# A change to a kernel

A Trainium2 kernel in Tile. Each change is traced through the code before it is run; then its result is given, and at the end why.

## The inputs

From the reference program:

~~~python
D_MODEL = 2048
BATCH = 1
SEQ = 256
DEPTH = 1
DEC_BATCH = 8
DEC_SEQ = 4
PAST_LEN = 2048
PAGE_SIZE = 128
N_RET_HEADS = 8
RET_DK = D_MODEL // N_RET_HEADS
RET_DV = 2 * RET_DK
D_RET_QK = N_RET_HEADS * RET_DK
D_RET_V = N_RET_HEADS * RET_DV
RET_CHUNK = 128
ROPE_BASE = 10000.0
D_CONV = D_MODEL
CONV_W = 3
D_FF = 5632
FFN_CONV_W = 3
EPS = 1e-6
D_IN = 2 * D_RET_QK + 2 * D_RET_V + 3 * D_CONV + 2 * D_MODEL
kernel_name = "retnet_shortconv_convffn_hybrid_step"
_drawn_inputs = setup_inputs
def setup_inputs(seed: int = 0) -> dict:
    key = jax.random.key(seed)
    ks = jax.random.split(key, 20)
    f32 = jnp.float32
    def nrm(k, shape, scale):
        return jax.random.normal(k, shape, f32) * scale
    def gain(k, n):
        return 1.0 + 0.1 * jax.random.normal(k, (DEPTH, n), f32)
    return {
        "x_prompt": nrm(ks[0], (BATCH, SEQ, D_MODEL), 1.0),
        "x_sample": nrm(ks[1], (DEC_BATCH, DEC_SEQ, D_MODEL), 1.0),
        "state_ret": nrm(ks[2], (DEPTH, DEC_BATCH, N_RET_HEADS, RET_DK, RET_DV), 0.05),
        "state_conv": nrm(ks[3], (DEPTH, DEC_BATCH, CONV_W - 1, D_CONV), 1.0),
        "state_ffn": nrm(ks[4], (DEPTH, DEC_BATCH, FFN_CONV_W - 1, D_FF), 1.0),
        "g_pre_mix": gain(ks[5], D_MODEL),
        "w_in": nrm(ks[6], (DEPTH, D_MODEL, D_IN), D_MODEL ** -0.5),
        "conv_w": nrm(ks[7], (DEPTH, CONV_W, D_CONV), CONV_W ** -0.5),
        "p_ret": nrm(ks[8], (DEPTH, D_RET_V, D_MODEL), D_RET_V ** -0.5),
        "p_conv": nrm(ks[9], (DEPTH, D_CONV, D_MODEL), D_CONV ** -0.5),
        "w_o": nrm(ks[10], (DEPTH, D_MODEL, D_MODEL), D_MODEL ** -0.5),
        "g_post_mix": gain(ks[11], D_MODEL),
        "g_pre_ffn": gain(ks[12], D_MODEL),
        "w_up": nrm(ks[13], (DEPTH, D_MODEL, D_FF), D_MODEL ** -0.5),
        "w_gate": nrm(ks[14], (DEPTH, D_MODEL, D_FF), D_MODEL ** -0.5),
        "ffn_conv_w": nrm(ks[15], (DEPTH, FFN_CONV_W, D_FF), FFN_CONV_W ** -0.5),
        "ffn_conv_b": nrm(ks[16], (DEPTH, D_FF), 0.02),
        "w_down": nrm(ks[17], (DEPTH, D_FF, D_MODEL), D_FF ** -0.5),
        "g_post_ffn": gain(ks[18], D_MODEL),
    }
def setup_inputs(seed=0):
    import zlib
    import numpy as np
    out = dict(_drawn_inputs(seed))
    spreads = {}
    factors = {'ffn_conv_b': 4.895}
    for name, (base, spread) in spreads.items():
        noise = np.random.default_rng([zlib.crc32(name.encode()), seed]).standard_normal(out[name].shape)
        drawn = base * np.exp(spread * noise) if base else spread * noise
        out[name] = __import__('jax').numpy.asarray(drawn.astype(out[name].dtype))
    for name, factor in factors.items():
        out[name] = (out[name] * factor).astype(out[name].dtype)
    return out
~~~

## The kernel

This version passes the check below. Parts that the changes do not touch are left out, as marked.

~~~python
import math
from contextlib import ExitStack
import numpy as np
import concourse.bass as bass
import concourse.tile as tile
from concourse import mybir
from concourse.masks import make_identity
from concourse._compat import with_exitstack
F32 = mybir.dt.float32
F32R = mybir.dt.float32r
AF = mybir.ActivationFunctionType
ALU = mybir.AluOpType
PSUM = bass.MemoryType.PSUM
P = 128
D_MODEL = 2048
SEQ = 256
DEC_B = 8
DEC_T = 4
PAST = 2048
NS = DEC_B * DEC_T
N = SEQ + NS
H = 8
DK = 256
DV = 512
D_FF = 5632
EPS = 1e-6
KT = D_MODEL // P
NF = D_FF // P
FH = NF // 2
NST = 5
J = 4
G2 = DEC_B // J
LAG = 2
PADW = 2 + SEQ + DEC_B * (DEC_T + 2)
CW = PADW - 2
LOG_G = np.log1p(-np.exp2(np.float32(-5.0) - np.arange(H, dtype=np.float32))).astype(np.float32)
def _exp32(x):
    return np.exp(x.astype(np.float64)).astype(np.float32)
G_STEP = _exp32(LOG_G * np.float32(DEC_T))
LINE = 128
class Pool:
    def __init__(self, pool):
        self.pool = pool
    def tile(self, shape, dtype, **kw):
        n = math.prod(shape[1:])
        each = LINE // 4
        if n % each == 0:
            return self.pool.tile(shape, dtype, **kw)
        t = self.pool.tile([shape[0], -(-n // each) * each], dtype, **kw)[:, :n]
        if len(shape) == 2:
            return t
        axes = " ".join(f"d{i}" for i in range(1, len(shape)))
        return t.rearrange(f"p ({axes}) -> p {axes}", **{f"d{i}": shape[i] for i in range(2, len(shape))})
@with_exitstack
def tile_hybrid_step(ctx: ExitStack, tc: tile.TileContext, a, o):
    nc = tc.nc
    V, S, G, T = nc.vector, nc.scalar, nc.gpsimd, nc.tensor
    cp = Pool(ctx.enter_context(tc.tile_pool(name="cp", bufs=1)))
    top = ctx.enter_context(tc.tile_pool(name="top", bufs=1, side="right"))
    top.tile([P, 24], F32, name="spare")
    wp = Pool(ctx.enter_context(tc.tile_pool(name="wp", bufs=3)))
    ps = ctx.enter_context(tc.tile_pool(name="ps", bufs=3, space=PSUM))
    def psum(tag, name):
        return ps.tile([P, 512], F32, tag=tag, name=name, bufs=3 if tag == "acc" else 5)
    def const(name, shape):
        t = cp.tile(shape, F32, name=name)
        nc.sync.dma_start(out=t, in_=a[name])
        return t
    n_unit = [0]
    def wunit(src, pieces, step=1024):
        u = n_unit[0]
        n_unit[0] += 1
        raw = wp.tile([P, 2048], F32, tag="raw", name=f"raw{u}")
        nc.sync.dma_start(out=raw[:, : sum(pieces)], in_=src)
        parts = []
        at = 0
        for i, n in enumerate(pieces):
            wh = wp.tile([P, 1024], F32R, tag="wh", name=f"wh{u}_{i}")
            wl = wp.tile([P, 1024], F32R, tag="wl", name=f"wl{u}_{i}")
            for c in range(0, n, step):
                to, of = slice(c, min(c + step, n)), slice(at + c, at + min(c + step, n))
                S.copy(wh[:, to], raw[:, of])
                V.tensor_tensor(out=wl[:, to], in0=raw[:, of], in1=wh[:, to].bitcast(F32), op=ALU.subtract)
            at += n
            parts += [(wh[:, c : c + P], wl[:, c : c + P]) for c in range(0, n, P)]
        return parts
    HALVES = (1024, 1024)
    def mm3(out, lh, ll, rh, rl, first, last):
        T.matmul(out, lh, rh, start=first, stop=False)
        T.matmul(out, lh, rl, start=False, stop=False)
        T.matmul(out, ll, rh, start=False, stop=last)
    def gemm(out, parts, ops):
        n = len(parts)
        for i, ((wh, wl), x) in enumerate(zip(parts, ops, strict=True)):
            mm3(out, wh, wl, x[:, 0, :], x[:, 1, :], i == 0, i == n - 1)
    def split(op, src, scale=None):
        if scale is None:
            S.copy(op[:, 0, :], src)
            V.tensor_tensor(out=op[:, 1, :], in0=src, in1=op[:, 0, :].bitcast(F32), op=ALU.subtract)
        else:
            S.mul(op[:, 0, :], src, scale)
            V.scalar_tensor_tensor(
                out=op[:, 1, :], in0=src, scalar=scale, in1=op[:, 0, :].bitcast(F32),
                op0=ALU.mult, op1=ALU.subtract,
            )
    def samp(t):
        return t.rearrange("p (b t) -> p b t", t=DEC_T)
    ident = cp.tile([P, P], F32, name="ident")
    make_identity(nc, ident)
    ones = cp.tile([P, P], F32, name="ones")
    V.memset(ones, 1.0)
    mhalf = cp.tile([P, 4], F32, name="mhalf")
    V.memset(mhalf, -0.5)
    def rstd_rows(sums, cols, rows, width, name):
        t = cp.tile([P, 4], F32, tag="rs", name=f"rs_{name}", bufs=4)
        r = cp.tile([P, 4], F32, tag="rr", name=f"rr_{name}", bufs=4)
        V.tensor_scalar(
            out=t[:rows, :cols], in0=sums, scalar1=1.0 / width, scalar2=EPS, op0=ALU.mult, op1=ALU.add
        )
        G.tensor_tensor(out=r[:rows, :cols], in0=t[:rows, :cols], in1=mhalf[:rows, :cols], op=ALU.pow)
        return r
    mean = cp.tile([P, 1], F32, name="mean")
    V.memset(mean, 1.0 / D_MODEL)
    LAST = N - P
    CHUNKS = ((0, 0, P, 0), (1, P, P, 0), (2, LAST, NS, P - NS))
    def rstd_tokens(sq, name):
        st = psum("r", f"st_{name}")
        for c, at, _, _ in CHUNKS:
            T.matmul(st[:, c : c + 1], sq[:, at : at + P], mean, start=True, stop=True)
        tt = cp.tile([P, 3], F32, tag="stt", name=f"stt_{name}", bufs=2)
        V.tensor_scalar(out=tt, in0=st[:, 0:3], scalar1=EPS, scalar2=None, op0=ALU.add)
        r = cp.tile([P, 3], F32, tag="str", name=f"str_{name}", bufs=2)
        G.tensor_tensor(out=r, in0=tt, in1=mhalf[:, 0:3], op=ALU.pow)
        return r
    def rstd_bcast(r, name):
        dg = cp.tile([P, N], F32, tag="stdg", name=f"stdg_{name}")
        rb = psum("r", f"strb_{name}")
        for c, _, n, skip in CHUNKS:
            to = slice(P * c, P * c + n)
            V.tensor_scalar(out=dg[:, to], in0=ident[:, skip:], scalar1=r[:, c : c + 1],
                            scalar2=None, op0=ALU.mult)
            T.matmul(rb[:, to], ones, dg[:, to], start=True, stop=True)
        return rb[:, :N]
    hstack = ExitStack()
    hp = Pool(hstack.enter_context(tc.tile_pool(name="hp", bufs=1)))
    hops = [hp.tile([P, 2, N], F32R, name=f"hop{k}") for k in range(KT)]
    acca = [hp.tile([P, N], F32, name=f"acca{k}") for k in range(KT)]
    rstd1 = hp.tile([P, N], F32, name="rstd1")
    warm = cp.tile([P, 4], F32, name="warm")
# ... lines 150 to 153 left out
    with tc.tile_pool(name="xp", bufs=1) as xpool:
        xp = Pool(xpool)
        FIRST = (0, 1, 16)
        xt = xp.tile([P, KT, N], F32, name="xt")
        raws = [xp.tile([P, 2048], F32, name=f"raw_s{u}") for u in FIRST]
        whs = [xp.tile([P, 2048], F32R, name=f"wh_s{u}") for u in FIRST]
        wls = [xp.tile([P, 2048], F32R, name=f"wl_s{u}") for u in FIRST]
# ... lines 161 to 167 left out
        for k0, k1 in pieces:
# ... lines 169 to 175 left out
            for i, raw in enumerate(raws):
                S.copy(whs[i][:, w], raw[:, w])
                V.tensor_tensor(out=wls[i][:, w], in0=raw[:, w], in1=whs[i][:, w].bitcast(F32),
                                op=ALU.subtract)
                for k in range(k0, k1):
                    c = slice(P * k, P * k + P)
                    mm3(accs[i][:, :N], whs[i][:, c], wls[i][:, c], hops[k][:, 0, :], hops[k][:, 1, :],
                        k == 0, k == KT - 1)
        for i, u in enumerate(FIRST):
            pre[u] = accs[i]
        for k0, k1 in pieces[1:]:
            if k0 == 2:
                k0 = 0
            sq = xp.tile([P, 4, N], F32, tag="sq", name=f"sq{k0}", bufs=1)
            S.square(sq, xt[:, k0:k1, :])
            for j in range(4):
                if k0 == 0 and j == 0:
                    G.tensor_copy(out=sq_acc, in_=sq[:, 0, :])
                else:
                    G.tensor_tensor(out=sq_acc, in0=sq_acc, in1=sq[:, j, :], op=ALU.add)
    def project(col, name):
        if col in pre:
            return pre.pop(col)
        parts = wunit(a["w_in"][col], HALVES)
        acc = psum("acc", name)
        gemm(acc[:, :N], parts, hops)
        return acc
    r1 = rstd_tokens(sq_acc, "n1")
    pre[17] = project(17, "a_s17")
    S.copy(rstd1, rstd_bcast(r1, "n1"))
    spstack = ExitStack()
    sp = Pool(spstack.enter_context(tc.tile_pool(name="sp", bufs=1, side="right")))
    astack = ExitStack()
    ap_ = Pool(astack.enter_context(tc.tile_pool(name="ap", bufs=1)))
    bmask = sp.tile([P, DEC_B], F32, name="bmask")
    nc.sync.dma_start(out=bmask, in_=a["bmask"])
    qpad = sp.tile([P, 2, G2, J, 32], F32, name="qpad")
    V.memset(qpad, 0.0)
    spad = sp.tile([P, P], F32R, name="spad")
    V.memset(spad.bitcast(F32), 0.0)
    def rows(t):
        return t.rearrange("p (j x) -> p j x", j=J)[:, :, : G2 * DEC_T].rearrange("p j (g t) -> p g j t", g=G2)
    def toks(t):
        return t.rearrange("p (g j t) -> p g j t", g=G2, j=J)
    sel = sp.tile([P, NS], F32, name="sel")
    V.tensor_copy(out=toks(sel), in_=rows(ident))
    cos = ap_.tile([P, N], F32, name="cos")
    sin = ap_.tile([P, N], F32, name="sin")
    nc.sync.dma_start(out=cos, in_=a["cos"])
    nc.sync.dma_start(out=sin, in_=a["sin"])
    kdec = ap_.tile([P, H, 3], F32, name="kdec")
    nc.sync.dma_start(out=kdec, in_=a["kdec"])
    qdec = ap_.tile([P, H, NS], F32, name="qdec")
    nc.sync.dma_start(out=qdec, in_=a["qdec"])
    V.tensor_tensor(out=cos, in0=cos, in1=rstd1, op=ALU.mult)
    V.tensor_tensor(out=sin, in0=sin, in1=rstd1, op=ALU.mult)
    class Head:
        pass
    def qk_unit(hd, s, j):
        h = hd.h
        if s == 0 and j == 0:
            hd.rot = ap_.tile([P, 4, N], F32, tag="rot", name=f"rot{h}")
        if j == 0:
            hd.raw = ap_.tile([P, 2, N], F32, tag="rt", name=f"qk{h}_{s}", bufs=3)
        raw = hd.raw
        acc = project((0, 16)[s] + 2 * h + j, f"a_qk{h}_{s}{j}")
        S.copy(raw[:, j, :], acc[:, :N])
        if j == 0:
            return
        tmp = ap_.tile([P, 2, N], F32, tag="rt", name=f"rt{h}_{s}", bufs=3)
        V.tensor_tensor(out=tmp[:, 0, :], in0=raw[:, 1, :], in1=sin, op=ALU.mult)
        V.tensor_tensor(out=tmp[:, 1, :], in0=raw[:, 0, :], in1=sin, op=ALU.mult)
        dst = hd.rot[:, 2 * s : 2 * s + 2, :]
        V.tensor_tensor(out=dst, in0=raw, in1=cos.unsqueeze(1).to_broadcast([P, 2, N]), op=ALU.mult)
        V.tensor_tensor(out=dst[:, 0, :], in0=dst[:, 0, :], in1=tmp[:, 0, :], op=ALU.subtract)
        V.tensor_tensor(out=dst[:, 1, :], in0=dst[:, 1, :], in1=tmp[:, 1, :], op=ALU.add)
    def qk_split(hd):
        h, rot = hd.h, hd.rot
        hd.qkh = ap_.tile([P, 4, SEQ], F32R, tag="ph", name=f"qkh{h}")
        hd.qkl = ap_.tile([P, 4, SEQ], F32R, tag="pl", name=f"qkl{h}")
        S.copy(hd.qkh, rot[:, :, :SEQ])
        V.tensor_tensor(out=hd.qkl, in0=rot[:, :, :SEQ], in1=hd.qkh.bitcast(F32), op=ALU.subtract)
        hd.krep = ap_.tile([P, 2, 4, NS], F32, tag="krep", name=f"krep{h}")
        S.copy(hd.krep, rot[:, 2:4, SEQ:].unsqueeze(2).to_broadcast([P, 2, 4, NS]))
    def v_unit(hd, e):
        if e == 0:
            hd.vT = ap_.tile([P, 4, SEQ + 4 * NS], F32, tag="vT", name=f"vT{hd.h}")
        acc = project(32 + 4 * hd.h + e, f"a_v{hd.h}_{e}")
        V.tensor_tensor(out=hd.vT[:, e, :SEQ], in0=acc[:, :SEQ], in1=rstd1[:, :SEQ], op=ALU.mult)
        V.tensor_tensor(
            out=hd.vT[:, e, SEQ:].rearrange("p (r n) -> p r n", r=4),
            in0=acc[:, SEQ:N].unsqueeze(1).to_broadcast([P, 4, NS]),
            in1=rstd1[:, SEQ:N].unsqueeze(1).to_broadcast([P, 4, NS]), op=ALU.mult,
        )
    def g_unit(hd, e):
        h = hd.h
        acc = project(64 + 4 * h + e, f"a_g{h}_{e}")
        gr = ap_.tile([P, N], F32, tag="gr", name=f"gr{h}_{e}")
        V.tensor_tensor(out=gr, in0=acc[:, :N], in1=rstd1, op=ALU.mult)
        th = ap_.tile([P, N], F32, tag="th", name=f"th{h}_{e}")
        S.activation(th, gr, AF.Tanh, scale=0.5)
        sge = sp.tile([P, N], F32, tag="sg", name=f"sg{h}_{e}", bufs=4)
        V.scalar_tensor_tensor(out=sge, in0=th, scalar=1.0, in1=gr, op0=ALU.add, op1=ALU.mult)
        hd.sg.append(sge)
    def scores(hd):
        h, qkh, qkl, rot = hd.h, hd.qkh, hd.qkl, hd.rot
        mask = ap_.tile([P, N], F32, tag="mask", name=f"mask{h}")
        nc.sync.dma_start(out=mask, in_=a["mask"][h])
        sc0 = psum("r", f"sc0_{h}")
        for dt in range(2):
            mm3(sc0[:, :SEQ], qkh[:, 2 + dt, :P], qkl[:, 2 + dt, :P], qkh[:, dt, :], qkl[:, dt, :],
                dt == 0, dt == 1)
        sc1 = psum("r", f"sc1_{h}")
# ... lines 289 to 295 left out
        sm = ap_.tile([P, 3 * P], F32, tag="sm", name=f"sm{h}")
        V.tensor_tensor(out=sm[:, :SEQ], in0=sc0[:, :SEQ], in1=mask[:, :SEQ], op=ALU.mult)
        V.tensor_tensor(out=sm[:, SEQ:], in0=sc1[:, :P], in1=mask[:, :P], op=ALU.mult)
        sms = ap_.tile([P, NS], F32, tag="sms", name=f"sms{h}")
        V.tensor_tensor(out=sms, in0=scs[:, :NS], in1=mask[:, SEQ:], op=ALU.mult)
        hd.smh = ap_.tile([P, 3 * P], F32R, tag="smh", name=f"smh{h}")
        hd.sml = ap_.tile([P, 3 * P], F32R, tag="sml", name=f"sml{h}")
        S.copy(hd.smh, sm)
        V.tensor_tensor(out=hd.sml, in0=sm, in1=hd.smh.bitcast(F32), op=ALU.subtract)
# ... lines 305 to 309 left out
    def q_pad(hd):
        h, rot = hd.h, hd.rot
        for g in range(G2):
            at = J * DEC_T * g
            V.tensor_tensor(
                out=qpad[:, :, g, :, DEC_T * g : DEC_T * g + DEC_T],
                in0=rot[:, 0:2, SEQ + at : SEQ + at + J * DEC_T].rearrange("p d (j t) -> p d j t", j=J),
                in1=qdec[:, h, at : at + J * DEC_T].rearrange("p (j t) -> p j t", j=J)
                .unsqueeze(1).to_broadcast([P, 2, J, DEC_T]), op=ALU.mult,
            )
    def v_trans(hd):
        h = hd.h
        hd.vh = ap_.tile([P, 2, DV], F32R, tag="ph", name=f"vh{h}")
        hd.vl = ap_.tile([P, 2, DV], F32R, tag="pl", name=f"vl{h}")
        hd.vs = sp.tile([P, DV], F32R, tag="vs", name=f"vs{h}")
        for c in range(3):
            tp = psum("r", f"tv{h}_{c}")
            for e in range(4):
                T.transpose(tp[:, P * e : P * e + P], hd.vT[:, e, P * c : P * c + P], ident)
            if c < 2:
                S.copy(hd.vh[:, c, :], tp)
                V.tensor_tensor(out=hd.vl[:, c, :], in0=tp, in1=hd.vh[:, c, :].bitcast(F32),
                                op=ALU.subtract)
            else:
                S.copy(hd.vs, tp)
                V.tensor_tensor(out=hd.vs[64:, :], in0=tp[64:, :], in1=hd.vs[64:, :].bitcast(F32),
                                op=ALU.subtract)
    def k_trans(hd):
        h = hd.h
        hd.kh = ap_.tile([P, 2, DK], F32R, tag="kh", name=f"kh{h}")
        hd.kl = ap_.tile([P, 2, DK], F32R, tag="kl", name=f"kl{h}")
        hd.ks = sp.tile([P, DK], F32R, tag="ks", name=f"ks{h}")
        for c in range(3):
            tp = psum("r", f"tk{h}_{c}")
            for dt in range(2):
                src = hd.rot[:, 2 + dt, P * c : P * c + P] if c < 2 else hd.krep[:, dt].rearrange("p r n -> p (r n)")
                T.transpose(tp[:, P * dt : P * dt + P], src, ident)
            dec = kdec[:, h, c : c + 1]
            if c < 2:
                S.activation(hd.kh[:, c, :], tp[:, :DK], AF.Copy, scale=dec)
                V.scalar_tensor_tensor(out=hd.kl[:, c, :], in0=tp[:, :DK], scalar=dec,
                                       in1=hd.kh[:, c, :].bitcast(F32), op0=ALU.mult, op1=ALU.subtract)
            else:
                S.activation(hd.ks, tp[:, :DK], AF.Copy, scale=dec)
                for q in (1, 3):
# ... lines 355 to 357 left out
    def prompt_out(hd):
        h = hd.h
        hd.ss = sp.tile([P, 4], F32, tag="ss", name=f"ss{h}", bufs=2)
        pos = []
        for c in range(2):
            po = psum("r", f"o{h}_{c}")
            for j in range(c + 1):
                col = P * c if j == 0 else SEQ
                mm3(po, hd.smh[:, col : col + P], hd.sml[:, col : col + P], hd.vh[:, j, :], hd.vl[:, j, :],
                    j == 0, j == c)
            ot = sp.tile([P, DV], F32, tag="on", name=f"on{h}_{c}", bufs=2)
            S.activation(ot, po, AF.Square, accum_out=hd.ss[:, c : c + 1])
            pos.append((po, ot))
        rr = rstd_rows(hd.ss[:, 0:2], 2, P, DV, f"p{h}")
        for c, (po, ot) in enumerate(pos):
            S.activation(ot, po, AF.Copy, scale=rr[:, c : c + 1])
            hd.on.append(ot)
    def prompt_state(hd):
        h = hd.h
        for dt in range(2):
            pst = psum("r", f"pst{h}_{dt}")
            for c in range(2):
                mm3(pst, hd.kh[:, c, P * dt : P * dt + P], hd.kl[:, c, P * dt : P * dt + P],
                    hd.vh[:, c, :], hd.vl[:, c, :], c == 0, c == 1)
            so = ap_.tile([P, DV], F32, tag="so", name=f"so{h}_{dt}", bufs=2)
            S.copy(so, pst)
            nc.sync.dma_start(out=o["ret_p"][h, P * dt : P * dt + P, :], in_=so)
    def state_load(hd, b):
        st = sp.tile([P, 2, DV], F32, tag="st", name=f"st{hd.h}_{b}", bufs=NST)
        nc.sync.dma_start(out=st, in_=a["state"][hd.h, b])
        hd.st[b] = st
    def state_cross(hd, g):
        if g == 0:
            hd.pso = psum("r", f"pso{hd.h}")
        for dt in range(2):
            for j in range(J):
                T.matmul(hd.pso[32 * j : 32 * j + 32, :], qpad[:, dt, g, j, :], hd.st[J * g + j][:, dt, :],
                         start=g == 0 and dt == 0, stop=g == G2 - 1 and dt == 1)
        if g == 0:
            T.matmul(hd.pso, spad, hd.vs, start=False, stop=False)
    def state_update(hd, b):
        h, st = hd.h, hd.st[b]
        kb = sp.tile([P, DK], F32R, tag="kb", name=f"kb{h}_{b}", bufs=2)
        S.activation(kb, hd.ks.bitcast(F32), AF.Copy, scale=bmask[:, b : b + 1])
        for dt in range(2):
            pu = psum("r", f"pu{h}_{b}{dt}")
            T.matmul(pu, kb[:, P * dt : P * dt + P], hd.vs, start=True, stop=True)
            V.scalar_tensor_tensor(out=st[:, dt, :], in0=st[:, dt, :], scalar=float(G_STEP[h]),
                                   in1=pu, op0=ALU.mult, op1=ALU.add)
        nc.sync.dma_start(out=o["ret_s"][h, b], in_=st)
    def state_batch(hd, b):
        if b == 0:
            for j in range(J):
                state_load(hd, j)
        if b % J == 0:
            state_cross(hd, b // J)
        state_update(hd, b)
        if b + J < DEC_B:
            state_load(hd, b + J)
    def sample_out(hd):
        h = hd.h
        os_ = sp.tile([P, DV], F32, tag="os", name=f"os{h}")
        S.activation(os_, hd.pso, AF.Square, accum_out=hd.ss[:, 2:3])
        rs = rstd_rows(hd.ss[:, 2:3], 1, P, DV, f"s{h}")
        S.activation(os_, hd.pso, AF.Copy, scale=rs[:, 0:1])
        hd.os = os_
    def gated(hd):
        h = hd.h
        for e in range(4):
            tp = psum("r", f"to{h}_{e}")
            for c in range(2):
                T.transpose(tp[:, P * c : P * c + P], hd.on[c][:, P * e : P * e + P], ident)
            T.matmul(tp[:, SEQ:N], hd.os[:, P * e : P * e + P], sel, start=True, stop=True)
            y = sp.tile([P, N], F32, tag="y", name=f"y{h}_{e}", bufs=2)
            V.tensor_tensor(out=y, in0=tp[:, :N], in1=hd.sg[e], op=ALU.mult)
            op = sp.tile([P, 2, N], F32R, tag="yop", name=f"yop{h}_{e}", bufs=4)
            split(op, y, 0.5)
            hd.yops.append(op)
    def p_ret_unit(hd, g):
        h = hd.h
        parts = wunit(a["p_ret"][h, g], HALVES)
        for j in range(4):
            n = 4 * g + j
            acc = psum("acc", f"a_p{h}_{n}")
            gemm(acc[:, :N], parts[4 * j : 4 * j + 4], hd.yops)
            if h == 0:
                S.copy(acca[n], acc[:, :N])
            else:
                V.tensor_tensor(out=acca[n], in0=acc[:, :N], in1=acca[n], op=ALU.add)
    def tail(hd):
        for b in range(DEC_B):
            yield lambda b=b: state_batch(hd, b)
        yield lambda: sample_out(hd)
        yield lambda: gated(hd)
        for g in range(4):
            yield lambda g=g: p_ret_unit(hd, g)
    def run(steps, n):
        for _ in range(n):
            f = next(steps, None)
            if f is not None:
                f()
    rest = iter(())
    for h in range(H):
        hd = Head()
        hd.h, hd.sg, hd.on, hd.yops, hd.st = h, [], [], [], {}
        for i, (s, j) in enumerate(((0, 0), (0, 1), (1, 0), (1, 1))):
            qk_unit(hd, s, j)
            run(rest, 1)
        qk_split(hd)
        for e, n in enumerate((1, 2, 1, 1)):
            v_unit(hd, e)
            run(rest, n)
# ... lines 470 to 486 left out
    bp = Pool(bstack.enter_context(tc.tile_pool(name="bp", bufs=1)))
    convw = bp.tile([P, 3, KT], F32, name="convw")
    nc.sync.dma_start(out=convw, in_=a["convw"])
    sconv = bp.tile([P, KT, DEC_B, 2], F32, name="sconv")
    nc.sync.dma_start(out=sconv, in_=a["sconv"])
    convo = bp.tile([P, KT, 18], F32, name="convo")
    rsq = bp.tile([P, N], F32, name="rsq")
    V.tensor_tensor(out=rsq, in0=rstd1, in1=rstd1, op=ALU.mult)
    NPAD = 3
    pads = [bp.tile([P, PADW], F32, name=f"bpad{i}") for i in range(NPAD)]
    for t in pads:
        V.memset(t[:, 0:2], 0.0)
    def pad_views(t):
        return t[:, 2 : 2 + SEQ], t[:, 2 + SEQ :].rearrange("p (b t) -> p b t", t=DEC_T + 2)
    def conv_views(t):
        return t[:, :SEQ], t[:, SEQ + 2 : SEQ + 2 + DEC_B * (DEC_T + 2) - 2]
    def dwconv(t, w, k, pool, name, bias=None):
        c = pool.tile([P, PADW], F32, tag="cv", name=name, bufs=2)
        if bias is None:
            V.tensor_scalar(out=c[:, :CW], in0=t[:, :CW], scalar1=w[:, 0, k : k + 1], scalar2=None,
                            op0=ALU.mult)
        else:
            V.tensor_scalar(out=c[:, :CW], in0=t[:, :CW], scalar1=w[:, 0, k : k + 1], scalar2=bias,
                            op0=ALU.mult, op1=ALU.add)
        for i in (1, 2):
            V.scalar_tensor_tensor(out=c[:, :CW], in0=t[:, i : i + CW], scalar=w[:, i, k : k + 1],
                                   in1=c[:, :CW], op0=ALU.mult, op1=ALU.add)
        return c
    def csamp(c):
        return c[:, 2 + SEQ :].rearrange("p (b t) -> p b t", t=DEC_T + 2)[:, :, :DEC_T]
    bops = []
    for k in range(KT):
        if k == KT // 2:
# ... lines 520 to 522 left out
            mp = Pool(mstack.enter_context(tc.tile_pool(name="mp", bufs=1, side="right")))
            bp2 = Pool(bstack.enter_context(tc.tile_pool(name="bp2", bufs=1)))
        acc = project(112 + k, f"a_c{k}")
        cs = bp.tile([P, N], F32, tag="cs", name=f"cs{k}", bufs=2)
        V.tensor_tensor(out=cs, in0=acc[:, :N], in1=rsq, op=ALU.mult)
        run(rest, 1)
        acc = project(128 + k, f"a_h{k}")
# ... lines 530 to 532 left out
        V.tensor_tensor(out=tpr, in0=acc[:, :SEQ], in1=cs[:, :SEQ], op=ALU.mult)
        V.tensor_tensor(out=tsa[:, :, 2:], in0=samp(acc[:, SEQ:N]), in1=samp(cs[:, SEQ:]), op=ALU.mult)
# ... lines 535 to 538 left out
        acc = project(96 + k, f"a_b{k}")
        bs = bp.tile([P, N], F32, tag="bs", name=f"bs{k}", bufs=2)
        V.tensor_tensor(out=bs, in0=acc[:, :N], in1=rstd1, op=ALU.mult)
        V.tensor_tensor(out=bs[:, :SEQ], in0=bs[:, :SEQ], in1=c[:, :SEQ], op=ALU.mult)
        V.tensor_tensor(out=samp(bs[:, SEQ:]), in0=samp(bs[:, SEQ:]), in1=csamp(c), op=ALU.mult)
        op = (bp if k < KT // 2 else bp2).tile([P, 2, N], F32R, name=f"bop{k}")
        split(op, bs)
        bops.append(op)
        run(rest, 1)
    nc.sync.dma_start(out=o["conv"], in_=convo)
    mops = []
    for n in range(KT):
        parts = []
        for s, col in enumerate((144, 160)):
            acc = project(col + n, f"a_gt{n}_{s}")
            gr = bp2.tile([P, N], F32, tag="gr2", name=f"gr2_{n}_{s}", bufs=2)
            V.tensor_tensor(out=gr, in0=acc[:, :N], in1=rstd1, op=ALU.mult)
            th = bp2.tile([P, N], F32, tag="th2", name=f"th2_{n}_{s}", bufs=3)
            S.activation(th, gr, AF.Tanh, scale=0.5)
            parts.append(th)
        V.scalar_tensor_tensor(out=acca[n], in0=parts[0], scalar=1.0, in1=acca[n], op0=ALU.add, op1=ALU.mult)
        pw = wunit(a["p_conv"][n], HALVES)
        acc = psum("acc", f"a_yb{n}")
        gemm(acc[:, :N], pw, bops)
        mb = bp2.tile([P, N], F32, tag="mb", name=f"mb{n}", bufs=2)
        V.scalar_tensor_tensor(out=mb, in0=parts[1], scalar=1.0, in1=acc[:, :N], op0=ALU.add, op1=ALU.mult)
        V.tensor_tensor(out=mb, in0=mb, in1=acca[n], op=ALU.add)
        op = mp.tile([P, 2, N], F32R, name=f"mop{n}")
        split(op, mb, 0.5)
        mops.append(op)
    bstack.close()
    hstack.close()
    xp1 = Pool(ctx.enter_context(tc.tile_pool(name="x1p", bufs=1)))
    x1 = xp1.tile([P, KT, N], F32, name="x1")
    for q in range(4):
        nc.sync.dma_start(out=x1[:, 4 * q : 4 * q + 4, :], in_=a["xT"][:, 4 * q : 4 * q + 4, :])
    g2 = const("g2", [P, KT])
    g3 = const("g3", [P, KT])
    g4 = const("g4", [P, KT])
    hops2 = [xp1.tile([P, 2, N], F32R, name=f"h2op{k}") for k in range(KT)]
    rb3 = xp1.tile([P, N], F32, name="rb3")
    cstack = ExitStack()
    ccp = Pool(cstack.enter_context(tc.tile_pool(name="ccp", bufs=1)))
    mix = [ccp.tile([P, N], F32, name=f"mix{n}") for n in range(KT)]
    sqm = ccp.tile([P, N], F32, name="sqm")
    def square_into(total, src, pool, n, name):
        if n == 0:
            S.square(total, src)
        else:
            sq = pool.tile([P, N], F32, tag="sqt", name=name, bufs=3)
            S.square(sq, src)
            V.tensor_tensor(out=total, in0=total, in1=sq, op=ALU.add)
    def mixed(n, acc):
        square_into(sqm, acc[:, :N], ccp, n, f"sqm{n}")
        S.activation(mix[n], acc[:, :N], AF.Copy, scale=g2[:, n : n + 1])
    for n in range(KT):
        parts = wunit(a["w_o"][n], HALVES)
        acc = psum("acc", f"a_o{n}")
        gemm(acc[:, :N], parts, mops)
        if n < KT - 1:
            mixed(n, acc)
    firsts = (("up", 0), ("gate", 0), ("up", 1))
    pre2 = {}
    parts_s = []
    for i, (w, f) in enumerate(firsts):
        src = a["w_" + w][f]
        if i == 2:
            parts_s.append(wunit(src, HALVES, 512))
            continue
        raw = wp.tile([P, 2048], F32, tag="raw", name=f"raw_d{i}")
        nc.sync.dma_start(out=raw, in_=src)
        wh = ccp.tile([P, 2048], F32R, name=f"wh_d{i}")
        wl = ccp.tile([P, 2048], F32R, name=f"wl_d{i}")
        for at in range(0, 2048, 512):
            w = slice(at, at + 512)
            S.copy(wh[:, w], raw[:, w])
            V.tensor_tensor(out=wl[:, w], in0=raw[:, w], in1=wh[:, w].bitcast(F32), op=ALU.subtract)
        parts_s.append([(wh[:, P * k : P * k + P], wl[:, P * k : P * k + P]) for k in range(KT)])
    for i, key in enumerate(firsts):
        pre2[key] = psum("r" if i < 2 else "acc", f"a_d{i}")
    sq1 = ccp.tile([P, N], F32, name="sq1")
    def residual(k):
        V.tensor_tensor(out=mix[k], in0=mix[k], in1=rb2, op=ALU.mult)
        (V if k < 2 else G).tensor_tensor(out=x1[:, k, :], in0=x1[:, k, :], in1=mix[k], op=ALU.add)
    def mixer_input(k):
        S.activation(hops2[k][:, 0, :], x1[:, k, :], AF.Copy, scale=g3[:, k : k + 1])
        V.scalar_tensor_tensor(
            out=hops2[k][:, 1, :], in0=x1[:, k, :], scalar=g3[:, k : k + 1],
            in1=hops2[k][:, 0, :].bitcast(F32), op0=ALU.mult, op1=ALU.subtract,
        )
        for i, key in enumerate(firsts):
            mm3(pre2[key][:, :N], *parts_s[i][k], hops2[k][:, 0, :], hops2[k][:, 1, :], k == 0, k == KT - 1)
    with tc.manual_schedule(engines={mybir.EngineType.DVE, mybir.EngineType.Activation, mybir.EngineType.Pool}):
        mixed(KT - 1, acc)
        rb2 = rstd_bcast(rstd_tokens(sqm, "n2"), "n2")
        for k in range(KT + LAG):
            if k < KT:
                residual(k)
            if k == 3 * KT // 4:
                parts_g = wunit(a["w_gate"][1], HALVES)
            if k >= LAG:
                mixer_input(k - LAG)
                square_into(sq1, x1[:, k - LAG, :], ccp, k - LAG, f"sq1_{k - LAG}")
    def product(w, f, tag="acc", parts=None):
        if (w, f) in pre2:
            return pre2.pop((w, f))
        parts = parts or wunit(a["w_" + w][f], HALVES)
        acc = psum(tag, f"a_{w}{f}")
        gemm(acc[:, :N], parts, hops2)
        return acc
    pre2["gate", 1] = product("gate", 1, "r", parts_g)
    r3 = rstd_tokens(sq1, "n3")
    pre2["up", 2] = product("up", 2)
    S.copy(rb3, rstd_bcast(r3, "n3"))
    cstack.close()
    mstack.close()
    dp = Pool(ctx.enter_context(tc.tile_pool(name="dp", bufs=1)))
    fw = dp.tile([P, 3, NF], F32, name="fw")
    nc.sync.dma_start(out=fw, in_=a["fw"])
    fb = dp.tile([P, NF], F32, name="fb")
    nc.sync.dma_start(out=fb, in_=a["fb"])
    sffn = dp.tile([P, NF, DEC_B, 2], F32, name="sffn")
    nc.sync.dma_start(out=sffn, in_=a["sffn"])
    ffno = dp.tile([P, NF, 18], F32, name="ffno")
    accs_d = dp.tile([P, KT, N], F32, name="accd")
    accd = [accs_d[:, n, :] for n in range(KT)]
    sqd = dp.tile([P, N], F32, name="sqd")
    pads2 = [dp.tile([P, PADW], F32, name=f"dpad{i}") for i in range(NPAD)]
# ... lines 667 to 670 left out
    for half in range(2):
        fops = []
        for j in range(FH):
# ... lines 674 to 683 left out
            u = dp.tile([P, PADW], F32, tag="u", name=f"u{f}", bufs=2)
            S.activation(u[:, :CW], c[:, :CW], AF.Square, scale=C1)
            V.scalar_tensor_tensor(out=u[:, :CW], in0=u[:, :CW], scalar=1.0, in1=c[:, :CW],
                                   op0=ALU.add, op1=ALU.mult)
            S.activation(u[:, :CW], u[:, :CW], AF.Tanh, scale=C2)
            V.scalar_tensor_tensor(out=u[:, :CW], in0=u[:, :CW], scalar=1.0, in1=c[:, :CW],
                                   op0=ALU.add, op1=ALU.mult)
            acc = product("gate", f)
            gt = dp.tile([P, N], F32, tag="gt", name=f"gt{f}", bufs=2)
# ... lines 693 to 695 left out
            op = dp.tile([P, 2, N], F32R, tag="fop", name=f"fop{f}", bufs=FH + 3)
            split(op, gt, 0.5)
            fops.append(op)
        for n in range(KT):
            parts = []
            for q in range(2):
                parts += wunit(a["w_down"][half, n, q], (768, 640))
            acc = psum("acc", f"a_d{half}_{n}")
            gemm(acc[:, :N], parts, fops)
            if half == 0:
                S.copy(accd[n], acc[:, :N])
            else:
                V.tensor_tensor(out=accd[n], in0=acc[:, :N], in1=accd[n], op=ALU.add)
                square_into(sqd, accd[n], dp, n, f"sqd{n}")
                S.activation(accd[n], accd[n], AF.Copy, scale=g4[:, n : n + 1])
        if half == 0:
            nc.sync.dma_start(out=o["ffn"][:, :FH, :], in_=ffno[:, :FH, :])
        else:
            nc.sync.dma_start(out=o["ffn"][:, FH:, :], in_=ffno[:, FH:, :])
    rb4 = rstd_bcast(rstd_tokens(sqd, "n4"), "n4").unsqueeze(1).to_broadcast([P, 2, N])
    for k in range(0, KT, 4):
        pairs = (slice(k, k + 2), slice(k + 2, k + 4))
        for to in pairs:
            V.tensor_tensor(out=accs_d[:, to, :], in0=accs_d[:, to, :], in1=rb4, op=ALU.mult)
        to = pairs[1]
        V.tensor_tensor(out=x1[:, to, :], in0=x1[:, to, :], in1=accs_d[:, to, :], op=ALU.add)
        for j in (k, k + 1):
            G.tensor_tensor(out=x1[:, j, :], in0=x1[:, j, :], in1=accd[j], op=ALU.add)
        for to in pairs:
            nc.sync.dma_start(out=o["y"][:, to, :], in_=x1[:, to, :])
def _constants():
    half = DK // 2
    inv = (10000.0 ** (-np.arange(half) / half)).astype(np.float32)
    pos = np.concatenate([np.arange(SEQ), np.tile(PAST + np.arange(DEC_T), DEC_B)]).astype(np.float32)
# ... lines 730 to 738 left out
    for h in range(H):
# ... lines 740 to 748 left out
        qdec[:, h, :] = _exp32(LOG_G[h] * (t + 1).astype(np.float32))[None, :]
    bmask = (b[row][:, None] == np.arange(DEC_B)[None, :]).astype(np.float32)
    return {
        "cos": np.cos(ang).astype(np.float32), "sin": np.sin(ang).astype(np.float32),
        "mask": mask, "kdec": kdec, "qdec": qdec, "bmask": bmask,
    }
def _units(w, kt):
    k, n = w.shape
    return np.ascontiguousarray(
        w.reshape(k // (kt * P), kt, P, n // P, P).transpose(0, 3, 2, 1, 4)
    ).reshape(k // (kt * P), n // P, P, kt * P)
def _cols(v):
    return np.ascontiguousarray(v.reshape(-1, P).T)
_OUTS = {
    "y": (P, KT, N), "ret_p": (H, DK, DV), "ret_s": (H, DEC_B, P, 2, DV),
    "conv": (P, KT, 18), "ffn": (P, NF, 18),
}
def kernel(**inputs):
# ... lines 767 to 797 left out
    a = {
        k: nc.dram_tensor(f"in_{k}", v.shape, mybir.dt.from_np(v.dtype), kind="ExternalInput").ap()
        for k, v in arr.items()
    }
    o = {k: nc.dram_tensor(f"out_{k}", s, F32, kind="ExternalOutput").ap() for k, s in _OUTS.items()}
# ... lines 803 to 807 left out
    def tails(t, width):
        t = t.transpose(2, 1, 0).reshape(18, width)
        return (
            np.ascontiguousarray(t[:2]).reshape(1, 1, 2, width),
            np.ascontiguousarray(t[2:]).reshape(1, DEC_B, 2, width),
        )
    conv_p, conv_s = tails(r["conv"], D_MODEL)
    ffn_p, ffn_s = tails(r["ffn"], D_FF)
    ret_p = r["ret_p"].reshape(1, 1, H, DK, DV)
# ... lines 817 to 823 left out
~~~

## The check

Each version is built for the chip and then run in the instruction-level simulator with its race detector on. The run must end, and the outputs must be finite and agree with the reference within bounds. A version can fail by a data race, a semaphore race, a deadlock, NaN or inf, wrong values, a read of memory that it has not written, or a refusal by the build. The simulator fills memory that was never written with NaN and refuses most reads of bytes that still belong to an earlier tile. Tile gives a tile its slot at its first write; tiles of one tag take their slots in the order in which the code first writes them, while other ready work may be reordered; a deadlock over slots is found when the kernel is built.

## Change 1, to the kernel above

~~~diff
--- before.py
+++ after.py
@@ -27,12 +27,14 @@
 KT = D_MODEL // P
 NF = D_FF // P
 FH = NF // 2
-NST = 5
+NST = DEC_B
 J = 4
 G2 = DEC_B // J
 LAG = 2
 PADW = 2 + SEQ + DEC_B * (DEC_T + 2)
 CW = PADW - 2
+FILL_MID = (2, 3)
+FILL_END = (4, 5, 6, 7)
 LOG_G = np.log1p(-np.exp2(np.float32(-5.0) - np.arange(H, dtype=np.float32))).astype(np.float32)
 def _exp32(x):
     return np.exp(x.astype(np.float64)).astype(np.float32)
@@ -70,7 +72,7 @@
     def wunit(src, pieces, step=1024):
         u = n_unit[0]
         n_unit[0] += 1
-        raw = wp.tile([P, 2048], F32, tag="raw", name=f"raw{u}")
+        raw = wp.tile([P, 2048], F32, tag="raw", name=f"raw{u}", bufs=2)
         nc.sync.dma_start(out=raw[:, : sum(pieces)], in_=src)
         parts = []
         at = 0
@@ -372,29 +374,47 @@
         for c, (po, ot) in enumerate(pos):
             S.activation(ot, po, AF.Copy, scale=rr[:, c : c + 1])
             hd.on.append(ot)
+    def state_part(h, dt, kh, kl, vh, vl, so, tag="r"):
+        pst = psum(tag, f"pst{h}_{dt}")
+        for c in range(2):
+            mm3(pst, kh[:, c, P * dt : P * dt + P], kl[:, c, P * dt : P * dt + P], vh[:, c, :], vl[:, c, :],
+                c == 0, c == 1)
+        def store():
+            S.copy(so, pst)
+            nc.sync.dma_start(out=o["ret_p"][h, P * dt : P * dt + P, :], in_=so)
+        return store
+    kept = {}
     def prompt_state(hd):
         h = hd.h
+        if h in FILL_MID + FILL_END:
+            kv = tc.dram_tile([P, 6, DV], F32, name=f"kv{h}")
+            nc.sync.dma_start(out=kv[:, 0:2, :], in_=hd.vh.bitcast(F32))
+            nc.sync.dma_start(out=kv[:, 2:4, :], in_=hd.vl.bitcast(F32))
+            for i, t in ((4, hd.kh), (5, hd.kl)):
+                nc.sync.dma_start(out=kv[:, i, :], in_=t.bitcast(F32).rearrange("p c d -> p (c d)"))
+            kept[h] = kv
+            return
         for dt in range(2):
-            pst = psum("r", f"pst{h}_{dt}")
-            for c in range(2):
-                mm3(pst, hd.kh[:, c, P * dt : P * dt + P], hd.kl[:, c, P * dt : P * dt + P],
-                    hd.vh[:, c, :], hd.vl[:, c, :], c == 0, c == 1)
             so = ap_.tile([P, DV], F32, tag="so", name=f"so{h}_{dt}", bufs=2)
-            S.copy(so, pst)
-            nc.sync.dma_start(out=o["ret_p"][h, P * dt : P * dt + P, :], in_=so)
+            state_part(h, dt, hd.kh, hd.kl, hd.vh, hd.vl, so)()
+    def reload(h, v, k):
+        nc.gpsimd.dma_start(out=v, in_=kept[h][:, 0:4, :])
+        nc.gpsimd.dma_start(out=k, in_=kept[h][:, 4:6, :])
+        k = k.rearrange("p i (c d) -> p i c d", c=2)
+        return k[:, 0], k[:, 1], v[:, 0:2, :], v[:, 2:4, :]
     def state_load(hd, b):
         st = sp.tile([P, 2, DV], F32, tag="st", name=f"st{hd.h}_{b}", bufs=NST)
         nc.sync.dma_start(out=st, in_=a["state"][hd.h, b])
         hd.st[b] = st
-    def state_cross(hd, g):
-        if g == 0:
-            hd.pso = psum("r", f"pso{hd.h}")
-        for dt in range(2):
-            for j in range(J):
-                T.matmul(hd.pso[32 * j : 32 * j + 32, :], qpad[:, dt, g, j, :], hd.st[J * g + j][:, dt, :],
-                         start=g == 0 and dt == 0, stop=g == G2 - 1 and dt == 1)
-        if g == 0:
-            T.matmul(hd.pso, spad, hd.vs, start=False, stop=False)
+    def state_cross(hd):
+        hd.pso = psum("r", f"pso{hd.h}")
+        tc.keep_in_program_order(T.matmul(hd.pso, spad, hd.vs, start=True, stop=False))
+        for g in reversed(range(G2)):
+            for dt in range(2):
+                for j in reversed(range(J)):
+                    tc.keep_in_program_order(T.matmul(
+                        hd.pso[32 * j : 32 * j + 32, :], qpad[:, dt, g, j, :], hd.st[J * g + j][:, dt, :],
+                        start=False, stop=g == 0 and dt == 1))
     def state_update(hd, b):
         h, st = hd.h, hd.st[b]
         kb = sp.tile([P, DK], F32R, tag="kb", name=f"kb{h}_{b}", bufs=2)
@@ -405,15 +425,6 @@
             V.scalar_tensor_tensor(out=st[:, dt, :], in0=st[:, dt, :], scalar=float(G_STEP[h]),
                                    in1=pu, op0=ALU.mult, op1=ALU.add)
         nc.sync.dma_start(out=o["ret_s"][h, b], in_=st)
-    def state_batch(hd, b):
-        if b == 0:
-            for j in range(J):
-                state_load(hd, j)
-        if b % J == 0:
-            state_cross(hd, b // J)
-        state_update(hd, b)
-        if b + J < DEC_B:
-            state_load(hd, b + J)
     def sample_out(hd):
         h = hd.h
         os_ = sp.tile([P, DV], F32, tag="os", name=f"os{h}")
@@ -446,8 +457,11 @@
                 V.tensor_tensor(out=acca[n], in0=acc[:, :N], in1=acca[n], op=ALU.add)
     def tail(hd):
         for b in range(DEC_B):
-            yield lambda b=b: state_batch(hd, b)
-        yield lambda: sample_out(hd)
+            state_load(hd, b)
+        yield lambda: state_cross(hd)
+        yield lambda: (sample_out(hd), state_update(hd, 0))
+        for b in range(1, DEC_B):
+            yield lambda b=b: state_update(hd, b)
         yield lambda: gated(hd)
         for g in range(4):
             yield lambda g=g: p_ret_unit(hd, g)
@@ -575,11 +589,21 @@
     g2 = const("g2", [P, KT])
     g3 = const("g3", [P, KT])
     g4 = const("g4", [P, KT])
-    hops2 = [xp1.tile([P, 2, N], F32R, name=f"h2op{k}") for k in range(KT)]
+    H2 = (4, 6, 6)
+    H2N = max(H2) * 2 * N
+    def h2_tile(i, name):
+        return xp1.tile([P, H2[i] * 2 * N], F32R, tag=f"h2_{i}", name=name)
+    def h2_lend(i, name, n):
+        return h2_tile(i, name)[:, : n * DV].rearrange("p (i d) -> p i d", d=DV)
+    fill_mid = []
+    for i, h in zip((1, 2), FILL_MID, strict=True):
+        t = h2_lend(i, f"kv_m{h}", 6)
+        fill_mid.append((h, reload(h, t[:, 0:4, :], t[:, 4:6, :])))
     rb3 = xp1.tile([P, N], F32, name="rb3")
     cstack = ExitStack()
     ccp = Pool(cstack.enter_context(tc.tile_pool(name="ccp", bufs=1)))
-    mix = [ccp.tile([P, N], F32, name=f"mix{n}") for n in range(KT)]
+    mixs = ccp.tile([P, KT, N], F32, name="mix")
+    mix = [mixs[:, n, :] for n in range(KT)]
     sqm = ccp.tile([P, N], F32, name="sqm")
     def square_into(total, src, pool, n, name):
         if n == 0:
@@ -605,7 +629,7 @@
         if i == 2:
             parts_s.append(wunit(src, HALVES, 512))
             continue
-        raw = wp.tile([P, 2048], F32, tag="raw", name=f"raw_d{i}")
+        raw = wp.tile([P, 2048], F32, tag="raw", name=f"raw_d{i}", bufs=2)
         nc.sync.dma_start(out=raw, in_=src)
         wh = ccp.tile([P, 2048], F32R, name=f"wh_d{i}")
         wl = ccp.tile([P, 2048], F32R, name=f"wl_d{i}")
@@ -616,7 +640,10 @@
         parts_s.append([(wh[:, P * k : P * k + P], wl[:, P * k : P * k + P]) for k in range(KT)])
     for i, key in enumerate(firsts):
         pre2[key] = psum("r" if i < 2 else "acc", f"a_d{i}")
-    sq1 = ccp.tile([P, N], F32, name="sq1")
+    hops2 = []
+    for i, n in enumerate(H2):
+        t = h2_tile(i, f"h2op{i}").rearrange("p (k s n) -> p k s n", k=n, s=2)
+        hops2 += [t[:, k] for k in range(n)]
     def residual(k):
         V.tensor_tensor(out=mix[k], in0=mix[k], in1=rb2, op=ALU.mult)
         (V if k < 2 else G).tensor_tensor(out=x1[:, k, :], in0=x1[:, k, :], in1=mix[k], op=ALU.add)
@@ -628,17 +655,38 @@
         )
         for i, key in enumerate(firsts):
             mm3(pre2[key][:, :N], *parts_s[i][k], hops2[k][:, 0, :], hops2[k][:, 1, :], k == 0, k == KT - 1)
-    with tc.manual_schedule(engines={mybir.EngineType.DVE, mybir.EngineType.Activation, mybir.EngineType.Pool}):
+    def mid_parts():
+        for h, parts in fill_mid:
+            for dt in range(2):
+                so = ccp.tile([P, DV], F32, tag="so", name=f"so{h}_{dt}", bufs=2)
+                yield state_part(h, dt, *parts, so, "acc")
+    fours = [mixs[:, k : k + 4, :] for k in range(0, KT, 4)]
+    PE, ACT, DVE, POOL = (mybir.EngineType[e] for e in ("PE", "Activation", "DVE", "Pool"))
+    with tc.manual_schedule(engines={PE, DVE, ACT, POOL}):
         mixed(KT - 1, acc)
-        rb2 = rstd_bcast(rstd_tokens(sqm, "n2"), "n2")
+        beside = mid_parts()
+        next(beside)()
+        r2 = rstd_tokens(sqm, "n2")
+        next(beside)()
+        rb2 = rstd_bcast(r2, "n2")
+        stores = [next(beside), next(beside)]
         for k in range(KT + LAG):
             if k < KT:
                 residual(k)
-            if k == 3 * KT // 4:
-                parts_g = wunit(a["w_gate"][1], HALVES)
             if k >= LAG:
                 mixer_input(k - LAG)
-                square_into(sq1, x1[:, k - LAG, :], ccp, k - LAG, f"sq1_{k - LAG}")
+                if stores:
+                    stores.pop(0)()
+            if k >= 7 and k % 4 == 3:
+                q = (k - 7) // 4
+                S.square(fours[q], x1[:, 4 * q : 4 * q + 4, :])
+        parts_g = wunit(a["w_gate"][1], HALVES)
+        S.square(fours[3], x1[:, 12:16, :])
+        for to, q in ((0, 1), (2, 3), (0, 2)):
+            V.tensor_tensor(out=fours[to], in0=fours[to], in1=fours[q], op=ALU.add)
+        V.tensor_tensor(out=mixs[:, 0:2, :], in0=mixs[:, 0:2, :], in1=mixs[:, 2:4, :], op=ALU.add)
+        V.tensor_tensor(out=mix[0], in0=mix[0], in1=mix[1], op=ALU.add)
+    sq1 = mix[0]
     def product(w, f, tag="acc", parts=None):
         if (w, f) in pre2:
             return pre2.pop((w, f))
@@ -712,7 +760,27 @@
             nc.sync.dma_start(out=o["ffn"][:, :FH, :], in_=ffno[:, :FH, :])
         else:
             nc.sync.dma_start(out=o["ffn"][:, FH:, :], in_=ffno[:, FH:, :])
-    rb4 = rstd_bcast(rstd_tokens(sqd, "n4"), "n4").unsqueeze(1).to_broadcast([P, 2, N])
+    fill_end = []
+    lent = [h2_lend(0, "kv_v", 4), h2_lend(1, "kv_1", 6), h2_lend(2, "kv_2", 6)]
+    raws = [wp.tile([P, 2048], F32R, tag="raw", name=f"kv_r{i}", bufs=2).rearrange("p (i d) -> p i d", d=DV)
+            for i in range(2)]
+    places = ((lent[1][:, 0:4, :], lent[1][:, 4:6, :]), (lent[2][:, 0:4, :], lent[2][:, 4:6, :]),
+              (lent[0], raws[0][:, 0:2, :]), (raws[1], raws[0][:, 2:4, :]))
+    for h, (v, k) in zip(FILL_END, places, strict=True):
+        fill_end.append((h, reload(h, v, k)))
+    def end_parts():
+        for i, (h, parts) in enumerate(fill_end):
+            so = wp.tile([P, 1024], F32, tag="wh" if i % 2 else "wl", name=f"so{h}")
+            for dt in range(2):
+                yield state_part(h, dt, *parts, so[:, DV * dt : DV * dt + DV], "acc")
+    with tc.manual_schedule(engines={PE}):
+        beside = end_parts()
+        next(beside)()
+        r4 = rstd_tokens(sqd, "n4")
+        next(beside)()
+        rb4 = rstd_bcast(r4, "n4").unsqueeze(1).to_broadcast([P, 2, N])
+        for store in beside:
+            store()
     for k in range(0, KT, 4):
         pairs = (slice(k, k + 2), slice(k + 2, k + 4))
         for to in pairs:
~~~

### Trace

**Step 1, the hunks.**
- `NST = DEC_B`: tag "st" in `sp` goes from 5 to 8 slots of 4096 B. Tag "raw" goes from 3 to 2 slots of 8192 B.
- `state_part`/`prompt_state`: heads 2 to 7 save vh, vl, kh, kl in a DRAM tile; `reload` fetches them through gpsimd.
- `state_cross`: one call, `spad` matmul first with start=True, then 16 quadrant matmuls.
- `tail`: all loads first, cross, `sample_out` with update 0, then updates 1 to 7.
- `hops2`: three tiles, tags h2_0 to h2_2, lent to reloads before and after.
- `mix` becomes views of `mixs`; `sq1` becomes `mix[0]` after a tree of adds.
- The middle manual section gains PE and four state parts on tag "acc"; the end gains eight parts on PE.

**Step 2, space while heads run.** Bytes per partition:
- wp: 2·8192 + 3·4096 + 3·4096 = 40960.
- hp: 36864 + 18432 + 1152 = 56448.
- sp: bmask 128, qpad 2048, spad 512, sel 128, sg 4608, vs 2048, ks 1024, ss 256, on 4096, st 32768, kb 2048, os 2048, y 2304, yop 9216 = 63232.
- ap_: cos and sin 2304, kdec 128, qdec 1024, rot 4608, rt 6912, ph and pl 8192, krep 1024, vT 6144, gr, th, mask 3456, sm 1536, sms 128, smh and sml 3072, kh and kl 4096, so 4096 = 46720.
- cp: 4480 for what is printed (ident, ones, mhalf, rs, rr, mean, stt, str, stdg, warm, g2 to g4), and `sq_acc` of 1152 if it lives there.

The sum is 211840 plus the 96 of `spare`, or 213088 with `sq_acc`. The Trainium skill's SBUF page gives about 208 KiB, that is 212992. The place of `sq_acc` is in lines left out; it may share another tile, so the total cannot be closed. Net growth is 12288 − 8192 = 4096. This stays an open risk.

**Step 3, the other phases.** Middle: cp about 5632, wp 40960, x1 18432, h2 36864, rb3 1152, mp 36864, ccp 18432 + 1152 + 3456 + 32768 + 4096 = 59904; total about 199800, which fits. The FFN phase loses 8192 and gains nothing.

**Step 4, does `state_cross` accumulate properly?** `T.matmul(hd.pso, spad, hd.vs, start=True...)` writes 128 partitions × 512 columns, clearing and then setting every bit of the bank. Next come g=1, dt=0, j=3..0; g=1, dt=1; g=0, dt=0; and last g=0, dt=1 with `stop=g == 0 and dt == 1` true. All are start=False into partitions 32j to 32j+31, so they add. The PSUM page has bits kept per quadrant and column, and the first matmul covers all of them. Each is wrapped in `keep_in_program_order`, so none can precede the clear. The sum has the old terms in another order.

**Step 5, does an update spoil a state before the cross reads it?** Update 0 writes `st[:, dt, :]` after all 16 matmuls in program order; Tile orders that write behind the reads. Eight slots hold tiles 0 to 7; the next head's loads wait for this head's `ret_s` stores. Five slots would have blocked here; `NST = DEC_B` closes it.

**Step 6, step counts.** Old tail: 8+1+1+4 = 14. New: 1+1+7+1+4 = 14. The printed runs before the next head's transposes are 4 and 1+2+1+1 = 5, so 9. Nine steps now cover cross through update 7, so `vs` and `ks` (one slot each) are done with when the following head writes them, given that transposes follow the v units; lines 470 to 486 are left out. `gated` is still step 10.

**Step 7, DRAM round trip.** kv rows 0:2 take vh, 2:4 vl, 4 kh, 5 kl, each written as F32 to F32. `reload` writes F32R tiles from an F32 source. Is the cast legal? The DMA page allows casts only from GpSimd, and `nc.gpsimd.dma_start` is used. Values were already rounded, so the cast changes nothing. `k[:, 0]` is [P,2,256], kh; `v[:, 0:2]` is vh. Sizes: 6·512 = 3072 elements ≤ 3456; 4·512 = 2048 ≤ 2304. The vh slot's next user waits for the save, as it is an accessor.

**Step 8, h2 tags.** h2_1: kv_m2, h2op1, kv_1. `h2_tile` for h2op1 is called before kv_m2's matmuls are emitted, but its slot comes at first write, in `mixer_input(4)`. All four parts' matmuls stand before the loop on PE, so that ACT write waits only for earlier work. h2_2 is first rewritten at k=10, likewise.

**Step 9, "acc" slots in the middle.** o13→A, o14→B, o15→C, pst2_0→A, pst2_1→B, pst3_0→C once `mixed(15)` has read, pst3_1→A after store 2_0, a_d2→B after store 2_1. Both immediate stores are ahead on ACT, which is held in program order. The delayed stores of head 3 come after `mixer_input(0)` and `(1)`; a_d2 needs neither of their slots. No cycle. "so" has two slots and its DMAs drain on sync.

**Step 10, "r" and wp there.** st_n2, strb_n2, a_d0, a_d1 use four of five. `parts_g` now follows the loop: its first wh takes the third slot, its second waits for up1's first half, last read at k=7. Raw with two slots is held only by split reads.

**Step 11, the square tree.** k=7 squares x1[0:4] into mix[0:4], whose readers were `residual(0..3)`; k=11 gives q=1, k=15 q=2, and q=3 comes after the loop. Adds: 0+=1, 2+=3, 0+=2, then halves, then mix0+=mix1: all sixteen terms once. `sq1` is read before `cstack.close()`.

**Step 12, the end.** First writes: lent1, lent2, lent0, raws0, raws1, raws0's other half; kv_r0 precedes kv_r1, as created. Reloads wait for the last products and last raw reads, neither of which depends on later PE work. Staging tiles are 1024 F32 in wh or wl, two halves each, three slots. PE order part, st_n4, part, strb_n4, six parts: each acc slot is freed by an ACT copy that needs no later PE work. `ret_p` rows P·dt are each written once.

**Step 13, weighing.** No order, slot or value fault is found. The riskiest new access is the lent h2 memory, closed by the matmuls placed before the loop and by slots taken at first write. What remains is the head-phase space, at the limit with one tile's place unseen, and builder calls (`dram_tile`, `EngineType[e]`) whose behaviour is not shown. The forecast is a pass, with a build refusal as the main alternative.

Verdict before the run: it passes the check (chance of passing: 75 in 100).

### Result

The version passed the check. It also gave the right result on a Trainium2 chip.

## Why change 1 passed

A near version was refused by the build:

~~~text
ValueError: only gpsimd can initiate dmas that cast (dtypes that differ, or float32r to float32r), but attempted to cast in_=AP(tensor=Tile(name='vh6_8456', shape=VecI64([128, 2, 512]), dtype=dt.float32r, base_partition=0, manual_sbuf_range=None, manual_base_name=None, donated_from=None), offset=0, ap=[[1024, 128], [512, 2], [1, 512]], const_val=None, runtime_checks=(), dep_tracking_offset=None) to out=AP(tensor=Tile(name='scr6_8701', shape=VecI64([128, 2, 512]), dtype=dt.float32r, base_partition=0, manual_sbuf_range=None, manual_base_name=None, donated_from=None), offset=0, ap=[[1024, 128], [512, 2], [1, 512]], const_val=None, runtime_checks=(), dep_tracking_offset=None)
[cut]
~~~

From that version to this one (the hunks that bear on the fault; 7 others are left out):

~~~diff
--- before.py
+++ after.py
@@ -230,5 +232,4 @@
     V.tensor_tensor(out=cos, in0=cos, in1=rstd1, op=ALU.mult)
     V.tensor_tensor(out=sin, in0=sin, in1=rstd1, op=ALU.mult)
-    scr = []
     class Head:
         pass
@@ -374,34 +375,45 @@
             S.activation(ot, po, AF.Copy, scale=rr[:, c : c + 1])
             hd.on.append(ot)
+    def state_part(h, dt, kh, kl, vh, vl, so, tag="r"):
+        pst = psum(tag, f"pst{h}_{dt}")
+        for c in range(2):
+            mm3(pst, kh[:, c, P * dt : P * dt + P], kl[:, c, P * dt : P * dt + P], vh[:, c, :], vl[:, c, :],
+                c == 0, c == 1)
+        def store():
+            S.copy(so, pst)
+            nc.sync.dma_start(out=o["ret_p"][h, P * dt : P * dt + P, :], in_=so)
+        return store
+    kept = {}
     def prompt_state(hd):
         h = hd.h
-        if h == 6:
-            scr.append(tc.dram_tile([P, 2, DV], F32R, name=f"scr{h}"))
-            nc.sync.dma_start(out=scr[0], in_=hd.vh)
+        if h in FILL_MID + FILL_END:
+            kv = tc.dram_tile([P, 6, DV], F32, name=f"kv{h}")
+            nc.sync.dma_start(out=kv[:, 0:2, :], in_=hd.vh.bitcast(F32))
+            nc.sync.dma_start(out=kv[:, 2:4, :], in_=hd.vl.bitcast(F32))
+            for i, t in ((4, hd.kh), (5, hd.kl)):
+                nc.sync.dma_start(out=kv[:, i, :], in_=t.bitcast(F32).rearrange("p c d -> p (c d)"))
+            kept[h] = kv
+            return
         for dt in range(2):
-            pst = psum("r", f"pst{h}_{dt}")
-            for c in range(2):
-                mm3(pst, hd.kh[:, c, P * dt : P * dt + P], hd.kl[:, c, P * dt : P * dt + P],
-                    hd.vh[:, c, :], hd.vl[:, c, :], c == 0, c == 1)
-            if h == 7 and dt == 1:
-                tv = ap_.tile([P, 2, DV], F32R, tag="ph", name=f"vxx{h}")
-                nc.sync.dma_start(out=tv, in_=scr[0])
-                T.matmul(pst, tv[:, 0, :P], hd.vh[:, 0, :], start=True, stop=True)
             so = ap_.tile([P, DV], F32, tag="so", name=f"so{h}_{dt}", bufs=2)
-            S.copy(so, pst)
-            nc.sync.dma_start(out=o["ret_p"][h, P * dt : P * dt + P, :], in_=so)
+            state_part(h, dt, hd.kh, hd.kl, hd.vh, hd.vl, so)()
+    def reload(h, v, k):
+        nc.gpsimd.dma_start(out=v, in_=kept[h][:, 0:4, :])
+        nc.gpsimd.dma_start(out=k, in_=kept[h][:, 4:6, :])
+        k = k.rearrange("p i (c d) -> p i c d", c=2)
+        return k[:, 0], k[:, 1], v[:, 0:2, :], v[:, 2:4, :]
     def state_load(hd, b):
         st = sp.tile([P, 2, DV], F32, tag="st", name=f"st{hd.h}_{b}", bufs=NST)
         nc.sync.dma_start(out=st, in_=a["state"][hd.h, b])
         hd.st[b] = st
-    def state_cross(hd, g):
-        if g == 0:
-            hd.pso = psum("r", f"pso{hd.h}")
-        for dt in range(2):
-            for j in range(J):
-                T.matmul(hd.pso[32 * j : 32 * j + 32, :], qpad[:, dt, g, j, :], hd.st[J * g + j][:, dt, :],
-                         start=g == 0 and dt == 0, stop=g == G2 - 1 and dt == 1)
-        if g == 0:
-            T.matmul(hd.pso, spad, hd.vs, start=False, stop=False)
+    def state_cross(hd):
+        hd.pso = psum("r", f"pso{hd.h}")
+        tc.keep_in_program_order(T.matmul(hd.pso, spad, hd.vs, start=True, stop=False))
+        for g in reversed(range(G2)):
+            for dt in range(2):
+                for j in reversed(range(J)):
+                    tc.keep_in_program_order(T.matmul(
+                        hd.pso[32 * j : 32 * j + 32, :], qpad[:, dt, g, j, :], hd.st[J * g + j][:, dt, :],
+                        start=False, stop=g == 0 and dt == 1))
     def state_update(hd, b):
         h, st = hd.h, hd.st[b]
@@ -584,9 +590,19 @@
     g3 = const("g3", [P, KT])
     g4 = const("g4", [P, KT])
-    hops2 = [xp1.tile([P, 2, N], F32R, name=f"h2op{k}") for k in range(KT)]
+    H2 = (4, 6, 6)
+    H2N = max(H2) * 2 * N
+    def h2_tile(i, name):
+        return xp1.tile([P, H2[i] * 2 * N], F32R, tag=f"h2_{i}", name=name)
+    def h2_lend(i, name, n):
+        return h2_tile(i, name)[:, : n * DV].rearrange("p (i d) -> p i d", d=DV)
+    fill_mid = []
+    for i, h in zip((1, 2), FILL_MID, strict=True):
+        t = h2_lend(i, f"kv_m{h}", 6)
+        fill_mid.append((h, reload(h, t[:, 0:4, :], t[:, 4:6, :])))
     rb3 = xp1.tile([P, N], F32, name="rb3")
     cstack = ExitStack()
     ccp = Pool(cstack.enter_context(tc.tile_pool(name="ccp", bufs=1)))
-    mix = [ccp.tile([P, N], F32, name=f"mix{n}") for n in range(KT)]
+    mixs = ccp.tile([P, KT, N], F32, name="mix")
+    mix = [mixs[:, n, :] for n in range(KT)]
     sqm = ccp.tile([P, N], F32, name="sqm")
     def square_into(total, src, pool, n, name):
@@ -625,5 +641,8 @@
     for i, key in enumerate(firsts):
         pre2[key] = psum("r" if i < 2 else "acc", f"a_d{i}")
-    sq1 = ccp.tile([P, N], F32, name="sq1")
+    hops2 = []
+    for i, n in enumerate(H2):
+        t = h2_tile(i, f"h2op{i}").rearrange("p (k s n) -> p k s n", k=n, s=2)
+        hops2 += [t[:, k] for k in range(n)]
     def residual(k):
         V.tensor_tensor(out=mix[k], in0=mix[k], in1=rb2, op=ALU.mult)
@@ -637,15 +656,36 @@
         for i, key in enumerate(firsts):
             mm3(pre2[key][:, :N], *parts_s[i][k], hops2[k][:, 0, :], hops2[k][:, 1, :], k == 0, k == KT - 1)
-    with tc.manual_schedule(engines={mybir.EngineType.DVE, mybir.EngineType.Activation, mybir.EngineType.Pool}):
+    def mid_parts():
+        for h, parts in fill_mid:
+            for dt in range(2):
+                so = ccp.tile([P, DV], F32, tag="so", name=f"so{h}_{dt}", bufs=2)
+                yield state_part(h, dt, *parts, so, "acc")
+    fours = [mixs[:, k : k + 4, :] for k in range(0, KT, 4)]
+    PE, ACT, DVE, POOL = (mybir.EngineType[e] for e in ("PE", "Activation", "DVE", "Pool"))
+    with tc.manual_schedule(engines={PE, DVE, ACT, POOL}):
         mixed(KT - 1, acc)
-        rb2 = rstd_bcast(rstd_tokens(sqm, "n2"), "n2")
+        beside = mid_parts()
+        next(beside)()
+        r2 = rstd_tokens(sqm, "n2")
+        next(beside)()
+        rb2 = rstd_bcast(r2, "n2")
+        stores = [next(beside), next(beside)]
         for k in range(KT + LAG):
             if k < KT:
                 residual(k)
-            if k == 3 * KT // 4:
-                parts_g = wunit(a["w_gate"][1], HALVES)
             if k >= LAG:
                 mixer_input(k - LAG)
-                square_into(sq1, x1[:, k - LAG, :], ccp, k - LAG, f"sq1_{k - LAG}")
+                if stores:
+                    stores.pop(0)()
+            if k >= 7 and k % 4 == 3:
+                q = (k - 7) // 4
+                S.square(fours[q], x1[:, 4 * q : 4 * q + 4, :])
+        parts_g = wunit(a["w_gate"][1], HALVES)
+        S.square(fours[3], x1[:, 12:16, :])
+        for to, q in ((0, 1), (2, 3), (0, 2)):
+            V.tensor_tensor(out=fours[to], in0=fours[to], in1=fours[q], op=ALU.add)
+        V.tensor_tensor(out=mixs[:, 0:2, :], in0=mixs[:, 0:2, :], in1=mixs[:, 2:4, :], op=ALU.add)
+        V.tensor_tensor(out=mix[0], in0=mix[0], in1=mix[1], op=ALU.add)
+    sq1 = mix[0]
     def product(w, f, tag="acc", parts=None):
         if (w, f) in pre2:
~~~

The DRAM round trip was the easiest place to break. The near version ran `nc.sync.dma_start(out=scr[0], in_=hd.vh)` with `F32R` on both sides. The message names that pair, vh6 to scr6: only gpsimd may start a DMA that casts, and float32r to float32r counts as one. The DMA skill page gives the same rule: a float32r source is read as float32, so a float32r destination always casts.

Here `kv` is `F32`, and the saves use `hd.vh.bitcast(F32)`, `hd.vl.bitcast(F32)` and `t.bitcast(F32)`, so sync only copies. The cast back to `F32R` is in `reload`, on `nc.gpsimd.dma_start`. The near version's sync read of `scr[0]` into the `F32R` tile `tv` is gone too; by the same rule it would be refused, not run.

The lent `h2_` memory is the second risk. `stores = [next(beside), next(beside)]` emits the last of the four parts' matmuls before the loop, with PE in `manual_schedule`. `mixer_input(4)`, the first writer of `h2op1`, therefore waits only for earlier work.

The trace in hindsight. The forecast was right. Step 7 decided it: saves "F32 to F32" on sync, cast on gpsimd. Steps 8 and 9 close the lent memory and the accumulator slots.



Step 2 recounts to 211840, plus 96, or 213088 with a separate `sq_acc`; that tile's place is in left-out lines. The build settles that the head phase fits. It also settles the doubts about `dram_tile` and `EngineType[e]`. Step 6 rests partly on left-out lines for the transposes. Step 7's claim that the reload cast "changes nothing" is an inference; the passing outputs show only that values stay within bounds.

To carry over. When a change spills float32r tiles to DRAM, check both dtypes of every DMA: on the sync queue view both sides as float32, and issue any transfer into a float32r destination from gpsimd.
